# A change to a kernel

A Trainium2 kernel in raw Bass. Each change is traced through the code before it is run; then its result is given, and at the end why.

## The inputs

From the reference program:

~~~python
D_MODEL = 1024
BATCH = 1
SEQ = 1024
DEPTH = 1
DEC_BATCH = 8
DEC_SEQ = 4
PAST_LEN = 4096
PAGE_SIZE = 128
N_HEADS = 8
HEAD_DIM = 64
N_KV_HEADS = 2
N_IDX_HEADS = 4
IDX_DIM = 64
CONV_DIM = 512
CONV_WIDTH = 3
D_FF = 2816
N_META = 16
TOPK_MAX = 256
TOPK_FRACTION = 4
Q_BLOCK = 128
ROPE_THETA = 500000.0
ROPE_FRACTION = 4
NORM_EPS = 1e-6
kernel_name = "dsa_shortconv_gated_hybrid_step"
_drawn_inputs = setup_inputs
def setup_inputs(seed: int = 0) -> dict:
    key = jax.random.key(seed)
    ks = jax.random.split(key, 24)
    n_pages = PAST_LEN // PAGE_SIZE
    n_used = DEC_BATCH * n_pages
    n_pool = n_used + n_used // 4
    f32 = jnp.float32
    nrm = lambda k, shp, s: jax.random.normal(k, shp, f32) * s
    page_table = jax.random.permutation(ks[0], n_pool)[:n_used].reshape(DEC_BATCH, n_pages).astype(jnp.int32)
    return {
        "x_prompt": nrm(ks[1], (BATCH, SEQ, D_MODEL), 1.0),
        "x_sample": nrm(ks[2], (DEC_BATCH, DEC_SEQ, D_MODEL), 1.0),
        "cache_k": nrm(ks[3], (DEPTH, n_pool, PAGE_SIZE, N_KV_HEADS, HEAD_DIM), 1.0),
        "cache_v": nrm(ks[4], (DEPTH, n_pool, PAGE_SIZE, N_KV_HEADS, HEAD_DIM), 1.0),
        "cache_kidx": nrm(ks[5], (DEPTH, n_pool, PAGE_SIZE, IDX_DIM), 1.0),
        "state_conv": nrm(ks[6], (DEPTH, DEC_BATCH, CONV_WIDTH - 1, CONV_DIM), 1.0),
        "state_ffn_conv": nrm(ks[7], (DEPTH, DEC_BATCH, CONV_WIDTH - 1, D_FF), 1.0),
        "page_table": page_table,
        "meta_tokens": nrm(ks[8], (N_META, D_MODEL), 1.0),
        "w_in": nrm(ks[9], (DEPTH, D_MODEL, _proj_width()), D_MODEL ** -0.5),
        "w_pa": nrm(ks[10], (DEPTH, N_HEADS * HEAD_DIM, D_MODEL), (N_HEADS * HEAD_DIM) ** -0.5),
        "w_pb": nrm(ks[11], (DEPTH, CONV_DIM, D_MODEL), CONV_DIM ** -0.5),
        "w_o": nrm(ks[12], (DEPTH, D_MODEL, D_MODEL), D_MODEL ** -0.5),
        "conv_w": nrm(ks[13], (DEPTH, CONV_WIDTH, CONV_DIM), CONV_WIDTH ** -0.5),
        "norm1": 1.0 + nrm(ks[14], (DEPTH, D_MODEL), 0.01),
        "norm2": 1.0 + nrm(ks[15], (DEPTH, D_MODEL), 0.01),
        "ffn_up": nrm(ks[16], (DEPTH, D_MODEL, 2 * D_FF), D_MODEL ** -0.5),
        "ffn_conv_w": nrm(ks[17], (DEPTH, CONV_WIDTH, D_FF), CONV_WIDTH ** -0.5),
        "ffn_down": nrm(ks[18], (DEPTH, D_FF, D_MODEL), D_FF ** -0.5),
        "norm_final": 1.0 + nrm(ks[19], (D_MODEL,), 0.01),
    }
def setup_inputs(seed=0):
    import zlib
    import numpy as np
    out = dict(_drawn_inputs(seed))
    spreads = {}
    factors = {'norm1': 4.08,
     'norm2': 32.346,
     'norm_final': 32.218,
     'cache_k': 4.153,
     'cache_v': 4.668,
     'cache_kidx': 4.337}
    for name, (base, spread) in spreads.items():
        noise = np.random.default_rng([zlib.crc32(name.encode()), seed]).standard_normal(out[name].shape)
        drawn = base * np.exp(spread * noise) if base else spread * noise
        out[name] = __import__('jax').numpy.asarray(drawn.astype(out[name].dtype))
    for name, factor in factors.items():
        out[name] = (out[name] * factor).astype(out[name].dtype)
    return out
~~~

## The kernel

This version passes the check below. Parts that the changes do not touch are left out, as marked.

~~~python
import numpy as np
import concourse.bass as bass
from concourse import mybir
from contextlib import ExitStack
F32 = mybir.dt.float32
F32R = mybir.dt.float32r
BF16 = mybir.dt.bfloat16
U8 = mybir.dt.uint8
I32 = mybir.dt.int32
U32 = mybir.dt.uint32
ACT = mybir.ActivationFunctionType
ALU = mybir.AluOpType
AX = mybir.AxisListType
D = 1024
SEQ = 1024
META = 16
TP = SEQ + META
NB, DS = 8, 4
NS = NB * DS
# ... lines 20 to 24 left out
TW = 3 * CH
KB = D // 128
H, HD, NKV, G = 8, 64, 2, 4
NIH = 4
# ... lines 29 to 35 left out
NEG = -3.0e38
BIG = 1.0e30
QC, KC, VC, QIC, KIC, WIC = 0, 512, 640, 768, 1024, 1088
CBC, CCC, CXC, GAC, GBC = 1092, 1604, 2116, 2628, 3652
PW = 4676
NT = 9
ROWS = [128] * 8 + [TOK - 1024]
QROWS = [128] * 8 + [TP - 1024]
NK = [min(128 * (i + 1), TP) for i in range(NT)]
# ... lines 45 to 51 left out
MOFF = []
# ... lines 53 to 57 left out
SQ = PAST // 4
SSW = SQ + NS
NSEL = NT - QB0 + 1
RUN = 8
GATHER = 128 * RUN
NGA = PAST // GATHER
PPG = GATHER // PAGE
GRP = 512
NGRP = PAST // GRP
# ... lines 67 to 76 left out
    R1 = R0 + KB * TW * 4
    W = R1 + 2 * KB * TW * 4
    C = W + 9 * 4096
# ... lines 80 to 82 left out
class At:
    def __init__(self, nc, at, end):
        self.nc, self.at, self.end = nc, at, end
    def __call__(self, name, shape, dtype=F32):
        size = {F32: 4, F32R: 4, BF16: 2, I32: 4, U32: 4, U8: 1}[dtype]
        for s in shape[1:]:
            size *= s
        t = self.nc.alloc_sbuf_tensor_at(name, shape, dtype, offset=self.at)
        self.at += (size + 31) // 32 * 32
        assert self.at <= self.end, (name, self.at, self.end)
        return t
# ... lines 94 to 100 left out
        self.eng, self.sem, self.n = eng, sem, 0
# ... lines 102 to 109 left out
def after(eng, sem, n):
    if isinstance(n, int):
        if n > 0:
            eng.wait_ge(sem, n)
    else:
        eng.wait_ge(sem, n)
def chunks(n, size=512):
    return [(a, min(size, n - a)) for a in range(0, n, size)]
# ... lines 118 to 128 left out
        self.ss, self.mean, self.root, self.inv = (by_token[:, x, :] for x in range(4))
        self.place = c("place_bf16", [128, 2, 128], BF16)
        self.identb = c("ident_bf16", [128, 128], BF16)
        self.rows = c("gather_rows", [128, NB * NGA], U32)
# ... lines 133 to 156 left out
    def flat(self, bank, n, rows=128):
        return self.ps[:].rearrange("p b c -> p (b c)")[0:rows, 512 * bank:512 * bank + n]
def tri(ap):
    return ap.rearrange("p (c n) -> p c n", c=3)
def split_product(pe, core, out_set, kblocks, wh, wl, bh, bl, rows=128, before=None):
    last = None
# ... lines 163 to 173 left out
    half = HD // 8
# ... lines 175 to 204 left out
    inv = np.power(500000.0, -np.arange(half) * 2.0 / rot).astype(np.float32)
# ... lines 206 to 223 left out
    rows = [r2(f"x_rows{s}", [128, D]) for s in range(3)]
# ... lines 225 to 232 left out
        sem = Sems(nc, ctx, "ld")
# ... lines 234 to 236 left out
        turned, small_turned, copied, zeroed = sem("turned"), sem("small_turned"), sem("copied"), sem("zeroed")
        saved, small_copied, squared, ss_ok = sem("saved"), sem("small_copied"), sem("squared"), sem("ss_ok")
        ins = core.i
        parts = [len(x_rows(ins, t)) for t in range(NT)]
        x_count = [16 * sum(parts[t % 3:t + 1:3]) for t in range(NT)]
        ident = core.c["ident"]
# ... lines 243 to 348 left out
        last = pe.matmul(core.flat(7, 16, ROWS[t])[:, t:t + 1], total[:, 128 * t:128 * t + ROWS[t]],
                         core.c["ones"][:, 0:1], start=True, stop=True)
# ... lines 351 to 356 left out
def norm_stage(nc, core, which, name, ahead, total=None):
# ... lines 358 to 360 left out
    sem = Sems(nc, None, name)
    summed, taken, rooted, own, spread = sem("summed"), sem("taken"), sem("rooted"), sem("own"), sem("spread")
    diagonal, scaled, hi, lo_even, lo_odd = sem("diagonal"), sem("scaled"), sem("hi"), sem("lo_even"), sem("lo_odd")
    spread_out = core.flat(3, TOK)
    def low(eng, k):
        eng.wait_ge(hi, k + 1)
        eng.tensor_tensor(core.al[:, k, 0:TOK], y[k][:], core.ah[:, k, 0:TOK].bitcast(F32), ALU.subtract)\
            .then_inc(lo_odd if k % 2 else lo_even, 1)
# ... lines 369 to 397 left out
                dve.tensor_scalar(diag[0:n, t, :], core.c["ident"][0:n, :], core.inv[0:n, t:t + 1], None, ALU.mult)\
# ... lines 399 to 416 left out
    def __init__(self, core, sem, free, start=0):
        self.core, self.free, self.start = core, free, start
        self.arrived = [sem(f"w_arrived{s}") for s in range(3)]
        self.hi_done, self.lo_done = sem("w_hi"), sem("w_lo")
        self.pieces = [0, 0, 0]
    def fetch(self, sp, n, slot, pieces):
        after(sp, self.lo_done, n - 2)
        for (a, b, m), src in pieces:
            dst = self.core.wr[slot][:, a:b].rearrange("p (k m) -> p k m", m=m)
            sp.dma_start(dst, src).then_inc(self.arrived[slot], 16)
    def hi(self, act, n, slot, arrived, used, width=1024):
        act.wait_ge(self.arrived[slot], arrived)
        after(act, used, self.free(n))
        act.activation(self.core.wh[slot][:, 0:width], self.core.wr[slot][:, 0:width], ACT.Copy)\
            .then_inc(self.hi_done, 1)
    def lo(self, eng, n, slot, width=1024):
        eng.wait_ge(self.hi_done, n + 1)
        eng.tensor_tensor(self.core.wl[slot][:, 0:width], self.core.wr[slot][:, 0:width],
                          self.core.wh[slot][:, 0:width].bitcast(F32), ALU.subtract).then_inc(self.lo_done, 1)
    def product(self, pe, n, slot, out_set, kblocks=KB, bh=None, bl=None, m=128, at=0, before=None):
        core = self.core
# ... lines 438 to 448 left out
        for n, (_, pieces) in enumerate(self.loads):
# ... lines 450 to 452 left out
    def hi(self, act, n):
        if n < len(self.loads):
            self.w.hi(act, n, n, 16 * len(self.loads[n][1]), None, self.loads[n][0])
    def lo(self, eng, n):
        if n < len(self.loads):
            self.w.lo(eng, n, n, self.loads[n][0])
# ... lines 459 to 462 left out
    sem = Sems(nc, None, "ix")
# ... lines 464 to 482 left out
    sem = Sems(nc, None, "ff")
# ... lines 484 to 488 left out
class Heads:
    def __init__(self, nc):
# ... lines 491 to 502 left out
        self.mask = c("mask", [128, MW], BF16)
# ... lines 504 to 509 left out
        self.row = [d(f"row{u}", [128, TW + 2]) for u in range(6)]
        self.junk = [d(f"count_junk{u}", [128, SSW], U8) for u in range(2)]
        self.count = d("count", [128, NSEL])
# ... lines 513 to 522 left out
        self.after_search = d.at
        self.bh = nc.alloc_sbuf_tensor_at("b_hi", [128, CB, TW], F32R, offset=Map.R0)
        self.raw = [nc.alloc_sbuf_tensor_at(f"raw_qkv{u}", [128, TW], F32, offset=Map.R0 + 4320 * u) for u in range(6)]
        e = At(nc, Map.R1 + 22528, Map.W)
        self.kqh = [e(f"kq_hi{u}", [128, TW], F32R) for u in range(1 + G)]
        self.kql = [e(f"kq_lo{u}", [128, TW], F32R) for u in range(1 + G)]
        self.bl = nc.alloc_sbuf_tensor_at("b_lo", [128, CB, TW], F32R, offset=Map.R0 + CB * TW * 4)
    def part(self, i):
        if i == NSEL - 1:
            return self.ss[:]
        qb = QB0 + i
        return self.s[0:QROWS[qb], SOFF[qb]:SOFF[qb] + NK[qb]]
    def rows(self, i):
        return 128 if i == NSEL - 1 else QROWS[QB0 + i]
def index_stage(nc, core, hd, w, acc_ready, following):
    r = At(nc, hd.behind_scores, Map.END)
    rot = [core.kit[:], core.qit[:, 0, :], core.qit[:, 1, :]]
    raw = [nc.alloc_sbuf_tensor_at(f"raw{u}", [128, TW], F32, offset=Map.R0 + 3 * 4320 + u * 4320) for u in range(3)]
# ... lines 541 to 544 left out
    kqh = [r(f"index_hi{u}", [128, TW], F32R) for u in range(2)]
    kql = [r(f"index_lo{u}", [128, TW], F32R) for u in range(2)]
    kqh.append(nc.alloc_sbuf_tensor_at("index_hi2", [128, TW], F32R, offset=Map.R0 + 3 * 4320))
    kql.append(nc.alloc_sbuf_tensor_at("index_lo2", [128, TW], F32R, offset=Map.R0 + 4 * 4320))
    with ExitStack() as ctx:
        sem = Sems(nc, ctx, "ix")
# ... lines 551 to 553 left out
        turned, keys_copied, stored = sem("turned"), sem("keys_copied"), sem("stored")
        scored, relued, summed, masked = sem("scored"), sem("relued"), sem("summed"), sem("masked")
        swapped, hi, lo, doubled = sem("swapped"), sem("hi"), sem("lo"), sem("doubled")
        blocks = range(QB0, NT)
        def bank(m):
            pair, odd = m // 2, m % 2
            return 3 * odd if m >= NIH * (NT - 1 - QB0) else 4 * (pair % 2) + 2 * odd
        with nc.Block() as block:
            @block.sync
            def _(sp):
                following.fetch(sp)
                sp.wait_ge(raw_copied, 1)
                sp.dma_start(raw[0][HD:128, :], raw[0][0:HD, :]).then_inc(doubled, 16)
                sp.wait_ge(roped, 3)
                for j in range(2):
                    for half in range(2):
                        for to in range(2):
                            sp.dma_start(core.qis[64 * to:64 * to + 64, 2 * j + half, :],
                                         core.qit[64 * half:64 * half + 64, j, TP:TOK]).then_inc(swapped, 16)
# ... lines 573 to 730 left out
    src = core.i["cache_kidx"].rearrange("a n (s q) d -> (a n s) (q d)", q=RUN)
# ... lines 732 to 734 left out
        sem = Sems(nc, ctx, "sx")
        gathered = [sem(f"gathered{s}") for s in range(ring)]
        turned, copied_a, copied_d = sem("turned"), sem("copied_a"), sem("copied_d")
# ... lines 738 to 831 left out
        self.core, self.hd, self.dve = core, hd, dve
        self.own, self.counted, self.folded = own, counted, folded
        self.at = 0
    def link(self, ins):
        ins.then_inc(self.own, 1)
        self.at = self.at + 1
# ... lines 838 to 840 left out
        hd = self.hd
# ... lines 842 to 855 left out
        hd, last = self.hd, NSEL - 1
# ... lines 857 to 862 left out
        hd, dve = self.hd, self.dve
# ... lines 864 to 886 left out
        hd = self.hd
# ... lines 888 to 891 left out
        hd = self.hd
# ... lines 893 to 916 left out
        sem = Sems(nc, ctx, "gt")
# ... lines 918 to 929 left out
        first = [CCC, CXC, CBC]
# ... lines 931 to 1192 left out
def rope_stage(nc, core, hd):
    r1 = At(nc, Map.R1, Map.R1 + 22528)
# ... lines 1195 to 1197 left out
    raw = [hd.raw[0], *hd.raw[2:]]
    dst = [hd.k[:], *(hd.q[:, g, :] for g in range(G))]
    count = len(raw)
    with ExitStack() as ctx:
        sem = Sems(nc, ctx, "ro")
# ... lines 1203 to 1208 stand in the diff
            if u == 0:
                eng.scalar_tensor_tensor(hd.kql[u][:], dst[u], -1.0, hd.kqh[u][:].bitcast(F32), ALU.mult, ALU.subtract)
            else:
                eng.tensor_tensor(hd.kql[u][:], dst[u], hd.kqh[u][:].bitcast(F32), ALU.subtract)
        def turn(pe, src, turned, copied):
            for i in range(3):
                if i == 2:
                    pe.wait_ge(copied, 1)
                if i < 2:
                    for t in range(4):
                        last = pe.transpose(core.flat(6 + i, 512)[:, 128 * t:128 * t + 128],
                                            src[:, 512 * i + 128 * t:512 * i + 128 * t + 128], core.c["ident"])
                else:
                    pe.transpose(core.flat(6, 128, ROWS[8]), src[:, 1024:TOK], core.c["ident"])
                    last = pe.transpose(core.flat(6, 256, NS)[:, 128:256], src[:, TP:TOK], core.c["ident"])
                last.then_inc(turned, 1)
        def untwist(act, turned, copied, dst, samples):
            for i in range(2):
                act.wait_ge(turned, i + 1)
                act.activation(dst[:, 4 * i:4 * i + 4, :].rearrange("p t d -> p (t d)"), core.flat(6 + i, 512), ACT.Copy)\
                    .then_inc(copied, 1)
            act.wait_ge(turned, 3)
            act.activation(dst[0:ROWS[8], 8, :], core.flat(6, 128, ROWS[8]), ACT.Copy)
            act.activation(samples, core.flat(6, 256, NS)[:, 128:256], ACT.Copy).then_inc(copied, 1)
        with nc.Block() as block:
# ... lines 1234 to 1248 left out
            def _(act):
# ... lines 1250 to 1257 left out
                ins.then_inc(v_hi, 1)
                untwist(act, k_turned, k_copied, k_out, s_out[:])
            @block.gpsimd
            def _(pool):
                for u in range(count):
                    pool.tensor_tensor(dst[u], raw[u][:], core.c["cos"], ALU.mult).then_inc(cosined, 1)
# ... lines 1264 to 1269 left out
            def _(dve):
                dve.memset(hd.qs[:].rearrange("p b n -> p (b n)"), 0.0).then_inc(zeroed, 1)
                for u in range(count):
# ... lines 1273 to 1278 left out
                    dve.tensor_tensor(dst[u], dst[u], tmp[u % 2][:], ALU.add).then_inc(roped, 1)
# ... lines 1280 to 1285 left out
                dve.wait_ge(roped, count)
# ... lines 1287 to 1292 left out
            def _(sp):
                def store(out, rows, samples, copied):
                    sp.wait_ge(copied, 3)
                    prompt = core.o[f"{out}_prompt"][0, 0].rearrange("t v d -> t (v d)")
                    sp.dma_start(prompt[0:1024].rearrange("(t p) d -> p t d", p=128), rows[:, 0:8, :]).then_inc(stored, 16)
# ... lines 1298 to 1316 stand in the diff
    got = [r0(f"gathered_kv{x}", [128, RUN * 128]) for x in range(4)]
    got.append(r2("gathered_kv4", [128, RUN * 128]))
    pt_new = r2("new_probs_turned", [NS, 128])
    got.append(nc.alloc_sbuf_tensor_at("gathered_kv5", [128, RUN * 128], F32, offset=hd.v_at))
    tail = At(nc, hd.end + 2 * NT * 128 * 4, Map.END)
    got.append(tail("gathered_kv6", [128, RUN * 128]))
    o_sb = tail("sample_values", [128, 128])
    got.append(r1("gathered_kv7", [128, RUN * 128]))
    freed = At(nc, (Map.C + 4 * CONSTS["cos"][0] + 31) // 32 * 32, Map.C + 4 * CONST_W)
# ... lines 1326 to 1400 stand in the diff
    def diagonal(sg, v):
        p = slice(64 * v, 64 * v + 64)
        src = core.flat(6, 128)[p, :].rearrange("p (b v g t) -> p v g b t", b=4, v=NKV, g=G)[:, v]
        a = TP + 16 * sg
        return raw[p, :, a:a + 16].rearrange("p g (b t) -> p g b t", t=DS), src
# ... lines 1406 to 1438 stand in the diff
                    after(pe, s_result, sg)
# ... lines 1440 to 1446 left out
                elif x < 25:
                    r, what = divmod(x - 1, 3)
# ... lines 1449 to 1474 left out
                elif VT0 <= x < ITEMS - 1:
                    grp, what = divmod(x - VT0, 2)
# ... lines 1477 to 1502 left out
                        last.then_inc(s_valued, 1)
# ... lines 1504 to 1537 stand in the diff
                    r, what = divmod(x - 1, 3)
                    if what < 2:
                        act.wait_ge(keys_turned, 2 * (NGRP * sg + r) + what + 1)
                        act.wait_ge(s_logits, (NGRP + 1) * sg + r + 1)
                        act.activation(kt[:, 2 * what, :], core.flat(6, 512), ACT.Copy).then_inc(kt_a, 1)
                elif x == 25:
                    act.wait_ge(topped, sg + 1)
                    act.activation(sp_[:], sp_[:], ACT.Exp, bias=stop_[:, sg:sg + 1], accum_out=ssum[:, sg:sg + 1])\
                        .then_inc(s_exped, 1)
                elif VT0 <= x < ITEMS - 1:
                    grp, what = divmod(x - VT0, 2)
                    done = (NGRP + 1) * sg + grp
                    if what == 0:
                        act.wait_ge(p_turned, done + 1)
                        if grp >= 2:
                            act.wait_ge(s_valued, done - 1)
                        if grp < NGRP:
                            act.activation(pt[grp % 2][:].rearrange("p s n -> p (s n)"), core.flat(6, 512), ACT.Copy)\
                                .then_inc(p_copied, 1)
                        else:
                            act.activation(pt_new[:], core.flat(6, 128, NS), ACT.Copy).then_inc(p_copied, 1)
                    elif grp == NGRP:
                        act.wait_ge(s_valued, done + 1)
                        act.wait_ge(s_inverted, sg + 1)
                        after(act, o_turned, sg)
                        act.activation(o_sb[:], core.flat(7, 128), ACT.Copy, scale=sinv[:, sg:sg + 1]).then_inc(o_copied, 1)
                elif x == ITEMS - 1:
                    act.wait_ge(o_turned, sg + 1)
                    for v in range(NKV):
# ... lines 1567 to 1612 stand in the diff
                slot, grp = 4 * (m % 2) + b4, y % 4
# ... lines 1614 to 1618 left out
            def gathers(y):
                sg, x = divmod(y, ITEMS)
                r, what = divmod(x - 1, 3)
# ... lines 1622 to 1632 left out
            for m in range(2):
# ... lines 1634 to 1659 stand in the diff
                    dve.wait_ge(s_logits, (NGRP + 1) * sg + 1)
                    dve.tensor_scalar(sp_[:, PAST:PAST + NS], core.flat(6, NS), 1.0, NEG, ALU.mult, ALU.max,
                                      accum_out=tops[:, NGRP:NGRP + 1]).then_inc(s_kept, 1)
                elif x < 25:
                    r, what = divmod(x - 1, 3)
                    if what < 2:
                        dve.wait_ge(keys_turned, 2 * (NGRP * sg + r) + what + 1)
                        dve.wait_ge(s_logits, (NGRP + 1) * sg + r + 1)
                        dve.tensor_copy(kt[:, 2 * what + 1, :], core.flat(7, 512)).then_inc(kt_d, 1)
                    else:
                        dve.wait_ge(s_logits, (NGRP + 1) * sg + r + 2)
                        dve.tensor_scalar(sp_[:, GRP * r:GRP * r + GRP], core.flat(6, 512), 1.0, NEG, ALU.mult, ALU.max,
                                          accum_out=tops[:, r:r + 1]).then_inc(s_kept, 1)
                elif x == 25:
                    dve.wait_ge(s_kept, (NGRP + 1) * (sg + 1))
                    dve.tensor_reduce(stop_[:, sg:sg + 1], tops[:], AX.X, ALU.max, negate=True).then_inc(topped, 1)
# ... lines 1676 to 1716 stand in the diff
    mb = [r2(f"mix_b_in{s}", [128, TW]) for s in range(2)]
    part = [r2(f"gated{s}", [128, TW]) for s in range(2)]
# ... lines 1719 to 1724 left out
        at = g2 if k < EARLY else g1
# ... lines 1726 to 1742 left out
    rows = [last2(f"y_rows{x}", [128, D]) for x in range(5)]
# ... lines 1744 to 1753 left out
    sem = Sems(nc, None, "mf")
# ... lines 1755 to 1764 left out
    conv, conv_ok, silued, padded = sem("conv"), sem("conv_ok"), sem("silued"), sem("padded")
# ... lines 1766 to 1770 left out
    turned, out_a, out_d = sem("y_turned"), sem("y_out_a"), sem("y_out_d")
# ... lines 1772 to 2286 left out
    core = Core(nc, ins, outs)
    core.hd = Heads(nc)
    hd = core.hd
# ... lines 2290 to 2314 left out
    ins = {name: nc.dram_tensor(f"in_{name}", list(a.shape), I32 if name == "page_table" else F32,
                                kind="ExternalInput").ap() for name, a in arrays.items()}
# ... lines 2317 to 2321 left out
~~~

## The check

Each version is built for the chip and then run in the instruction-level simulator with its race detector on. The run must end, and the outputs must be finite and agree with the reference within bounds. A version can fail by a data race, a semaphore race, a deadlock, NaN or inf, wrong values, a read of memory that it has not written, or a refusal by the build. The simulator fills memory that was never written with NaN and refuses most reads of bytes that still belong to an earlier tile.

## Change 1, to the kernel above

~~~diff
--- before.py
+++ after.py
@@ -1203,6 +1203,7 @@
         partner, sined, cosined, roped = sem("partner"), sem("sined"), sem("cosined"), sem("roped")
         v_turned, v_copied, k_turned, k_copied = sem("v_turned"), sem("v_copied"), sem("k_turned"), sem("k_copied")
         stored, zeroed, hi, v_hi = sem("stored"), sem("zeroed"), sem("hi"), sem("v_hi")
+        mask_rows = sem("mask_rows")
         v_parts = [(slice(0, 128), slice(0, NT - 1)), (slice(0, QROWS[-1]), slice(NT - 1, NT))]
         def low(eng, u):
             eng.wait_ge(hi, u + 1)
@@ -1298,19 +1299,27 @@
                     sp.dma_start(prompt[1024:TP], rows[0:QROWS[8], 8, :]).then_inc(stored, 16)
                     sp.dma_start(core.o[f"{out}_sample"][0].rearrange("b s v d -> (b s) (v d)"), samples)\
                         .then_inc(stored, 16)
+                last_mask = hd.mask[:, MOFF[NT - 1]:MOFF[NT - 1] + TP]
+                for g in range(1, G):
+                    n = QROWS[NT - 1]
+                    sp.dma_start(last_mask[n * g:n * g + n, :], last_mask[0:n, :]).then_inc(mask_rows, 16)
                 store("v", hd.v, hd.vs[:], v_copied)
                 store("k", k_out, s_out[:], k_copied)
                 sp.wait_ge(stored, 96)
+                sp.wait_ge(mask_rows, 16 * (G - 1))
 def attention_stage(nc, core, hd, ahead):
-    steps, group_pairs = NT * H, NT * H // 2
     core.rh = nc.alloc_sbuf_tensor_at("attention_hi", [128, G, TW], F32R, offset=Map.R0)
     core.rl = nc.alloc_sbuf_tensor_at("attention_lo", [128, G, TW], F32R, offset=Map.R0 + G * TW * 4)
     raw = nc.alloc_sbuf_tensor_at("attention", [128, G, TW], F32, offset=Map.R0 + G * TW * 4)
+    LASTQ, STEPS = NT - 1, 1 + G * (NT - 1)
     r1 = At(nc, Map.R1, Map.R1 + 22528)
     probs = [r1(f"probs{x}", [128, TP]) for x in range(4)]
-    top, sums, inv = (r1(name, [128, steps]) for name in ("row_min", "sums", "inverse_sums"))
+    top, sums = (r1(name, [128, 2 * STEPS]) for name in ("row_min", "sums"))
     tops, stop_, ssum, sinv = (r1(n, [128, w]) for n, w in (
         ("sample_maxima", NGRP + 1), ("sample_top", 2), ("sample_sums", 2), ("sample_inverse", 2)))
+    behind = At(nc, Map.R1 + 22528 + 2 * (1 + G) * 4320, Map.W)
+    inv = behind("inverse_sums", [128, G, NKV, 64])
+    last_q = [behind(f"last_queries{x}", [128, G, 16], F32R) for x in range(2)]
     r0 = At(nc, Map.R0, Map.R0 + G * TW * 4)
     r2 = At(nc, Map.R2, Map.R2 + 4 * TW * 4 + 4 * TP)
     sp_ = r2("sample_probs", [128, PAST + NS])
@@ -1326,75 +1335,77 @@
     pt_at = freed.at
     kt = freed("keys_turned", [128, 4, GRP])
     pt = [nc.alloc_sbuf_tensor_at(f"sample_probs_turned{x}", [128, 4, 128], F32, offset=pt_at + 2048 * x) for x in range(2)]
-    wide = NT * 2 * 128 * 4
-    ph = [nc.alloc_sbuf_tensor_at(f"probs_turned_hi{x}", [128, NT, 2, 128], F32R, offset=Map.W + 2 * wide * x) for x in range(2)]
-    pl = [nc.alloc_sbuf_tensor_at(f"probs_turned_lo{x}", [128, NT, 2, 128], F32R, offset=Map.W + 2 * wide * x + wide)
-          for x in range(2)]
-    pr = [nc.alloc_sbuf_tensor_at(f"probs_turned{x}", [128, NT, 2, 128], F32, offset=Map.W + 2 * wide * x + wide)
-          for x in range(2)]
-    slim = NT * 2 * 16 * 4
-    at = Map.C - 4 * slim
-    lph = [nc.alloc_sbuf_tensor_at(f"last_turned_hi{x}", [128, NT, 2, 16], F32R, offset=at + 2 * slim * x) for x in range(2)]
-    lpl = [nc.alloc_sbuf_tensor_at(f"last_turned_lo{x}", [128, NT, 2, 16], F32R, offset=at + 2 * slim * x + slim)
-           for x in range(2)]
-    lpr = [nc.alloc_sbuf_tensor_at(f"last_turned{x}", [128, NT, 2, 16], F32, offset=at + 2 * slim * x + slim)
-           for x in range(2)]
+    q_hi = nc.alloc_sbuf_tensor_at("kq_hi_all", [128, 1 + G, 1080], F32R, offset=Map.R1 + 22528)
+    q_lo = nc.alloc_sbuf_tensor_at("kq_lo_all", [128, 1 + G, 1080], F32R, offset=Map.R1 + 22528 + (1 + G) * 4320)
+    def turned_buffers(name, at, size, tiles, n):
+        shape = [128, tiles, NKV, n]
+        return [tuple(nc.alloc_sbuf_tensor_at(f"{name}{what}{x}", shape, kind, offset=at + size * (2 * x + half))
+                      for what, half, kind in (("_hi", 0, F32R), ("_lo", 1, F32R), ("", 1, F32))) for x in range(2)]
+    SHORT = 2
+    last_buffers = turned_buffers("last_turned", Map.W, 9216, NT, G * 16)
+    buffers = turned_buffers("probs_turned", Map.W, 9216, NT - 1, 128)
+    short_buffers = turned_buffers("short_turned", Map.C - 8192, 2048, SHORT, 128)
     keys = core.i["cache_k"].rearrange("a n (s q) v d -> (a n s) (q v d)", q=RUN)
     values_ = core.i["cache_v"].rearrange("a n (s q) v d -> (a n s) (q v d)", q=RUN)
     ident, place = core.c["ident"], core.place[:]
-    T_LAG, FULL = 3, 4 * (NT - 1)
     ITEMS = 46
     VT0 = 27
-    LAST_ITEM = 8 * NT - 2
+    PARTS = 4
+    FREED = 1 + G * (LASTQ - SHORT)
     sem = Sems(nc, None, "at")
-    logits, masked, exped, normed = sem("logits"), sem("masked"), sem("exped"), sem("normed")
-    inverted, turned, t_copied, hi, lo = sem("inverted"), sem("turned"), sem("t_copied"), sem("hi"), sem("lo")
-    valued, r_ok, padded, split_hi = sem("valued"), sem("r_ok"), sem("padded"), sem("split_hi")
+    logits, masked, exped, turned, t_copied = sem("logits"), sem("masked"), sem("exped"), sem("turned"), sem("t_copied")
+    hi, lo, valued, evicted = sem("hi"), sem("lo"), sem("valued"), sem("evicted")
+    inverted, spread, normed, packed = sem("inverted"), sem("spread"), sem("normed"), sem("packed")
+    padded, split_hi = sem("padded"), sem("split_hi")
     gathered = [sem(f"gathered{x}") for x in range(8)]
     keys_turned, kt_a, kt_d, s_logits, s_kept = (
         sem("keys_turned"), sem("kt_a"), sem("kt_d"), sem("sample_logits"), sem("sample_kept"))
     topped, s_exped, s_inverted = sem("sample_topped"), sem("sample_exped"), sem("sample_inverted")
     p_turned, p_copied, s_valued, o_copied, o_turned, s_result = (
         sem("p_turned"), sem("p_copied"), sem("s_valued"), sem("o_copied"), sem("o_turned"), sem("s_result"))
-    def of(i):
-        qb, h = divmod(i, H)
-        return qb, h // G, h % G
-    def bank(i):
-        return 0 if of(i)[0] == NT - 1 else 2 * (i % 2)
-    def pieces(j):
-        qb = of(j)[0]
-        if qb < 4:
-            return [(range(0, qb + 1), 128)]
-        if qb < NT - 1:
-            return [(range(0, 4), 128), (range(4, qb + 1), 128)]
-        return [(range(0, qb), 128), (range(qb, qb + 1), NK[qb] - 128 * qb)]
-    before = [0]
-    for j in range(steps):
-        before.append(before[-1] + len(pieces(j)))
-    def piece(j, x):
-        tiles, rows = pieces(j)[x]
-        qb = of(j)[0]
-        n, pair = QROWS[qb], j // 2
-        src = core.flat(4, len(tiles) * n, rows).rearrange("p (k n) -> p k n", n=n)
-        where = (slice(0, rows), slice(tiles[0], tiles[-1] + 1), j % 2, slice(0, n))
-        three = (ph, pl, pr) if qb < NT - 1 else (lph, lpl, lpr)
-        return (src, *(t[pair % 2][where] for t in three))
-    def turning(i):
-        return i - T_LAG if T_LAG <= i < steps + T_LAG else -1
-    def values_due(i):
-        if i == 2 * FULL + 3:
-            return FULL - 1
-        pair = (i - 6) // 2
-        return pair if i % 2 == 0 and 0 <= pair < group_pairs and pair != FULL - 1 else -1
-    weight = [(0 if i < 5 else max(2.2, 0.4 * (of(i)[0] + 1))) for i in range(steps)]
+    def block_of(s):
+        return LASTQ if s == 0 else LASTQ - 1 - (s - 1) // G
+    def rows_of(s):
+        return G * QROWS[LASTQ] if s == 0 else 128
+    def end_of(b):
+        return G * b
+    def first_bank(s, v):
+        return (5 if s == 0 else 2) * v
+    def pieces(s):
+        qb = block_of(s)
+        if qb == LASTQ:
+            return [((0,), range(8), 128), ((1,), range(8), 128), ((0, 1), range(8, 9), QROWS[LASTQ])]
+        if qb < 2:
+            return [((0, 1), range(qb + 1), 128)]
+        runs = [range(0, qb + 1)] if qb < 4 else [range(0, 4), range(4, qb + 1)]
+        return [((v,), run, 128) for v in range(NKV) for run in runs]
+    count = [0]
+    for s in range(STEPS):
+        count.append(count[-1] + len(pieces(s)))
+    def buffers_of(s):
+        return (last_buffers if s == 0 else buffers if block_of(s) >= SHORT else short_buffers)[s % 2]
+    def piece(s, x):
+        heads, tiles, rows = pieces(s)[x]
+        n, v = rows_of(s), slice(heads[0], heads[-1] + 1)
+        src = core.flat(4, len(heads) * len(tiles) * n, rows)\
+            .rearrange("p (k v n) -> p k v n", v=len(heads), n=n)
+        return (src, *(t[0:rows, tiles[0]:tiles[-1] + 1, v, :] for t in buffers_of(s)))
+    def block_ended(t, lag):
+        return (t - lag) // G if 0 <= t - lag < STEPS and (t - lag) % G == 0 else -1
+    def columns(b):
+        qb = LASTQ - b
+        return slice(128 * qb, 128 * qb + QROWS[qb])
+    weight = [1.0 for t in range(STEPS)]
+    FIRST_ITEM, LAST_ITEM = 2, 31
+    weight = [w if FIRST_ITEM <= t < LAST_ITEM else 0 for t, w in enumerate(weight)]
     due = [0]
-    for i in range(steps):
-        for part in range(2):
-            share = (sum(weight[:i]) + (part + 1) * weight[i] / 2) / sum(weight[:LAST_ITEM])
-            due.append(min(2 * ITEMS, int(2 * ITEMS * share)))
-    def items(i, part):
-        at = 2 * i + part
-        return range(due[at], due[at + 1]) if i < steps else range(0)
+    for t in range(STEPS):
+        for part in range(PARTS):
+            share = (sum(weight[:t]) + (part + 1) * weight[t] / PARTS) / sum(weight)
+            due.append(min(2 * ITEMS, int(2 * ITEMS * share + 1e-6)))
+    def items(t, part):
+        at = PARTS * t + part
+        return range(due[at], due[at + 1]) if t < STEPS else range(0)
     def half(r, s):
         a = 128 * (4 * (r % 2) + s)
         return slice(a, a + 128)
@@ -1406,33 +1417,61 @@
     with nc.Block() as block:
         @block.sync
         def _(sp):
-            sp.wait_ge(valued, FULL)
+            sp.wait_ge(valued, FREED)
             ahead.fetch(sp)
         @block.tensor
         def _(pe):
-            def turn(j, x):
-                n = QROWS[of(j)[0]]
-                tiles, rows = pieces(j)[x]
-                pe.wait_ge(normed, j + 1)
-                after(pe, t_copied, before[j] + x)
+            def turn(s, x):
+                heads, tiles, rows = pieces(s)[x]
+                n, a = rows_of(s), 0
+                pe.wait_ge(exped, 2 * s + heads[-1] + 1)
+                after(pe, t_copied, count[s] + x)
                 for k in tiles:
-                    a = n * (k - tiles[0])
-                    last = pe.transpose(core.flat(4, 512, rows)[:, a:a + n], probs[j % 4][0:n, 128 * k:128 * k + rows],
-                                        ident[0:n, 0:n])
+                    for v in heads:
+                        last = pe.transpose(core.flat(4, 512, rows)[:, a:a + n],
+                                            probs[2 * (s % 2) + v][0:n, 128 * k:128 * k + rows], ident[0:n, 0:n])
+                        a += n
                 last.then_inc(turned, 1)
-            def values(pair):
-                qb = pair // 4
-                n = QROWS[qb]
-                p_hi, p_lo = (ph[pair % 2], pl[pair % 2]) if qb < NT - 1 else (lph[pair % 2], lpl[pair % 2])
-                pe.wait_ge(lo, before[2 * pair + 2])
-                after(pe, r_ok, pair)
+            def score(s):
+                qb = block_of(s)
+                n, q = rows_of(s), slice(128 * qb, 128 * qb + QROWS[qb])
+                after(pe, masked, 2 * s)
+                if s == 0:
+                    pe.wait_ge(packed, 2)
+                for a, width in chunks(NK[qb]):
+                    for x, (half, ks) in enumerate(((0, hd.kqh), (0, hd.kql), (1, hd.kqh))):
+                        for v in range(NKV):
+                            p = slice(64 * v, 64 * v + 64)
+                            mine = last_q[half][p, :, :].rearrange("p g q -> p (g q)") if s == 0 else                                 (hd.kqh, hd.kql)[half][1 + (s - 1) % G][p, q]
+                            last = pe.matmul(core.flat(first_bank(s, v), NK[qb], n)[:, a:a + width], mine,
+                                             ks[0][p, a:a + width], start=(x == 0), stop=(x == 2))
+                last.then_inc(logits, 1)
+            def values(s):
+                qb = block_of(s)
+                n = rows_of(s)
+                p_hi, p_lo, _ = buffers_of(s)
+                pe.wait_ge(lo, count[s + 1])
+                after(pe, evicted, s)
+                if s and (s - 1) % G == 0:
+                    pe.wait_ge(normed, (s - 1) // G + 1)
                 for k in range(qb + 1):
                     rows = min(128, NK[qb] - 128 * k)
                     for x, (a, b) in enumerate(((hd.vh, p_hi), (hd.vh, p_lo), (hd.vl, p_hi))):
-                        last = pe.matmul(core.flat(5, 2 * n).rearrange("p (g n) -> p g n", g=2),
-                                         a[0:rows, k, :], b[0:rows, k, :, 0:n],
-                                         start=(k == 0 and x == 0), stop=(k == qb and x == 2))
+                        last = pe.matmul(core.flat(5, NKV * n).rearrange("p (v n) -> p v n", v=NKV),
+                                         a[0:rows, k, :], b[0:rows, k, :, :], start=(k == 0 and x == 0),
+                                         stop=(k == qb and x == 2))
                 last.then_inc(valued, 1)
+            def spread_inverses(b, bank):
+                n = rows_of(end_of(b))
+                pe.wait_ge(inverted, b + 1)
+                if bank == 5:
+                    pe.wait_ge(evicted, end_of(b) + 1)
+                else:
+                    pe.wait_ge(masked, 2 * STEPS)
+                for g in range(G if b else 1):
+                    last = pe.transpose(core.flat(bank, 512)[:, n * g:n * g + n],
+                                        inv[0:n, g, :, :].rearrange("p v d -> p (v d)"), ident[0:n, 0:n])
+                last.then_inc(spread, 1)
             def sample_item(y):
                 sg, x = divmod(y, ITEMS)
                 if x == 0:
@@ -1504,34 +1543,43 @@
                 elif x == ITEMS - 1:
                     pe.wait_ge(o_copied, sg + 1)
                     pe.transpose(core.flat(6, 128), o_sb[:], ident).then_inc(o_turned, 1)
-            for i in range(steps + 5):
-                if values_due(i) >= 0:
-                    values(values_due(i))
-                j = turning(i)
-                if j >= 0:
-                    turn(j, 0)
-                for y in items(i, 0):
+            for t in range(STEPS + 2):
+                s = t - 1
+                if 0 <= s < STEPS:
+                    turn(s, 0)
+                    if block_ended(t, 3) >= 0:
+                        spread_inverses(block_ended(t, 3), 5)
+                for y in items(t, 0):
                     sample_item(y)
-                if i < steps:
-                    qb, v, g = of(i)
-                    n, p = QROWS[qb], slice(64 * v, 64 * v + 64)
-                    after(pe, masked, i if qb == NT - 1 else i - 1)
-                    for a, width in chunks(NK[qb]):
-                        for x, (q, k) in enumerate(((hd.kqh, hd.kqh), (hd.kqh, hd.kql), (hd.kql, hd.kqh))):
-                            last = pe.matmul(core.flat(bank(i), NK[qb], n)[:, a:a + width],
-                                             q[1 + g][p, 128 * qb:128 * qb + n], k[0][p, a:a + width],
-                                             start=(x == 0), stop=(x == 2))
-                    last.then_inc(logits, 1)
-                if j >= 0 and len(pieces(j)) > 1:
-                    turn(j, 1)
-                for y in items(i, 1):
-                    sample_item(y)
+                if t < STEPS:
+                    score(t)
+                if t == STEPS + 1:
+                    spread_inverses(NT - 1, 2)
+                if t >= 2:
+                    values(t - 2)
+                for x in range(1, PARTS):
+                    if 0 <= s < STEPS and x < len(pieces(s)):
+                        turn(s, x)
+                    for y in items(t, x):
+                        sample_item(y)
         @block.scalar
         def _(act):
-            def high(j, x):
-                act.wait_ge(t_copied, before[j] + x + 1)
-                _, p_hi, _, p_raw = piece(j, x)
+            def high(s, x):
+                act.wait_ge(t_copied, count[s] + x + 1)
+                _, p_hi, _, p_raw = piece(s, x)
                 act.activation(p_hi, p_raw, ACT.Copy).then_inc(hi, 1)
+            def evict(s):
+                qb, n = block_of(s), rows_of(s)
+                act.wait_ge(valued, s + 1)
+                for v in range(NKV):
+                    p = slice(64 * v, 64 * v + 64)
+                    src = core.flat(5, NKV * n)[p, n * v:n * v + n]
+                    if s == 0:
+                        dst, src = raw[p, :, columns(0)], src.rearrange("p (g q) -> p g q", g=G)
+                    else:
+                        dst = raw[p, (s - 1) % G, 128 * qb:128 * qb + n]
+                    ins = act.activation(dst, src, ACT.Copy)
+                ins.then_inc(evicted, 1)
             def sample_item(y):
                 sg, x = divmod(y, ITEMS)
                 if 0 < x < 25:
@@ -1567,46 +1615,44 @@
                         dst, src = diagonal(sg, v)
                         ins = act.activation(dst, src, ACT.Copy)
                     ins.then_inc(s_result, 1)
-            for i in range(steps + 5):
-                j = turning(i)
-                if j >= 0:
-                    high(j, 0)
-                for y in items(i, 0):
+            act.activation(last_q[0][:], q_hi[:, 1:1 + G, 128 * LASTQ:TP], ACT.Copy).then_inc(packed, 1)
+            for t in range(STEPS + 2):
+                s = t - 1
+                if 0 <= s < STEPS:
+                    high(s, 0)
+                for y in items(t, 0):
                     sample_item(y)
-                if i < steps:
-                    qb = of(i)[0]
-                    row = probs[i % 4][0:QROWS[qb], 0:NK[qb]]
-                    act.wait_ge(masked, i + 1)
-                    act.activation(row, row, ACT.Exp, scale=-1.0, bias=top[0:QROWS[qb], i:i + 1],
-                                   accum_out=sums[0:QROWS[qb], i:i + 1]).then_inc(exped, 1)
-                if j >= 0 and len(pieces(j)) > 1:
-                    high(j, 1)
-                pair = values_due(i)
-                if pair >= 0:
-                    qb, v, g = of(2 * pair)
-                    n, p = QROWS[qb], slice(64 * v, 64 * v + 64)
-                    act.wait_ge(valued, pair + 1)
-                    act.activation(raw[p, g:g + 2, 128 * qb:128 * qb + n],
-                                   core.flat(5, 2 * n)[p, :].rearrange("p (g n) -> p g n", g=2), ACT.Copy).then_inc(r_ok, 1)
-                for y in items(i, 1):
-                    sample_item(y)
-                if i >= steps + 1:
-                    g = i - steps - 1
-                    if g == 0:
-                        act.wait_ge(r_ok, FULL)
+                if t < STEPS:
+                    n, k = rows_of(t), NK[block_of(t)]
+                    for v in range(NKV):
+                        row, x = probs[2 * (t % 2) + v][0:n, 0:k], 2 * t + v
+                        act.wait_ge(masked, x + 1)
+                        act.activation(row, row, ACT.Exp, scale=-1.0, bias=top[0:n, x:x + 1],
+                                       accum_out=sums[0:n, x:x + 1]).then_inc(exped, 1)
+                if t >= 2:
+                    evict(t - 2)
+                for x in range(1, PARTS):
+                    if 0 <= s < STEPS and x < len(pieces(s)):
+                        high(s, x)
+                    for y in items(t, x):
+                        sample_item(y)
+                if STEPS - 4 <= t < STEPS - 1:
+                    ahead.hi(act, t - (STEPS - 4))
+                if t in (STEPS - 1, STEPS):
+                    if t == STEPS - 1:
+                        act.wait_ge(normed, NT - 1)
                         act.wait_ge(s_valued, 2 * (NGRP + 1))
-                    act.activation(core.rh[:, g, 0:1024], raw[:, g, 0:1024], ACT.Copy).then_inc(split_hi, 1)
-                    if g < 3:
-                        ahead.hi(act, g)
-            act.wait_ge(r_ok, group_pairs)
-            act.wait_ge(s_result, 2)
-            act.wait_ge(padded, 1)
-            act.activation(core.rh[:, :, 1024:TW], raw[:, :, 1024:TW], ACT.Copy).then_inc(split_hi, 1)
+                        act.wait_ge(s_result, 2)
+                        act.wait_ge(padded, 1)
+                    for g in range(2 * (t - STEPS + 1), 2 * (t - STEPS + 1) + 2):
+                        act.activation(core.rh[:, g, 128:TW], raw[:, g, 128:TW], ACT.Copy).then_inc(split_hi, 1)
+            act.wait_ge(normed, NT)
+            act.activation(core.rh[:, :, 0:128], raw[:, :, 0:128], ACT.Copy).then_inc(split_hi, 1)
         @block.gpsimd
         def _(pool):
-            def low(j, x):
-                pool.wait_ge(hi, before[j] + x + 1)
-                _, p_hi, p_lo, p_raw = piece(j, x)
+            def low(s, x):
+                pool.wait_ge(hi, count[s] + x + 1)
+                _, p_hi, p_lo, p_raw = piece(s, x)
                 pool.tensor_tensor(p_lo, p_raw, p_hi.bitcast(F32), ALU.subtract).then_inc(lo, 1)
             def gather(m, b4):
                 sg, y = divmod(m, 8)
@@ -1634,26 +1680,41 @@
                 for b4 in range(4):
                     gather(m, b4)
             pool.memset(raw[:, :, TOK:TW], 0.0).then_inc(padded, 1)
-            for i in range(steps + 5):
-                j = turning(i)
-                for part in range(2):
-                    if j >= 0 and part < len(pieces(j)):
-                        low(j, part)
-                    for y in items(i, part):
+            for t in range(STEPS + 2):
+                s = t - 1
+                for x in range(PARTS):
+                    if 0 <= s < STEPS and x < len(pieces(s)):
+                        low(s, x)
+                    for y in items(t, x):
                         gathers(y)
-            pool.wait_ge(valued, group_pairs)
-            for n in range(3):
+            ahead.lo(pool, 0)
+            pool.wait_ge(valued, STEPS)
+            for n in range(1, 3):
                 ahead.lo(pool, n)
             for slot in range(8):
                 pool.wait_ge(gathered[slot], 16 * 8)
         @block.vector
         def _(dve):
-            def copy(j, x):
-                pair = j // 2
-                dve.wait_ge(turned, before[j] + x + 1)
-                after(dve, valued, FULL if pair in (FULL, FULL + 1) else pair - 1)
-                src, _, _, p_raw = piece(j, x)
+            def copy(s, x):
+                dve.wait_ge(turned, count[s] + x + 1)
+                after(dve, valued, max(s - 1, 0))
+                src, _, _, p_raw = piece(s, x)
                 dve.tensor_copy(p_raw, src).then_inc(t_copied, 1)
+            def invert(b):
+                s = end_of(b)
+                n = rows_of(s)
+                first, heads = (0, 1) if b == 0 else (2 * (s - G + 1), G)
+                dve.wait_ge(exped, 2 * s + 2)
+                after(dve, spread, b)
+                mine = sums[0:n, first:first + NKV * heads].rearrange("p (g v) -> p g v", v=NKV)
+                dve.reciprocal(inv[0:n, 0:heads, :, :], mine.unsqueeze(3).broadcast_to([n, heads, NKV, 64]))                    .then_inc(inverted, 1)
+            def norm(b, bank):
+                n = rows_of(end_of(b)) if b else QROWS[LASTQ]
+                dve.wait_ge(spread, b + 1)
+                dve.wait_ge(evicted, end_of(b) + 1)
+                mine = raw[:, :, columns(b)]
+                dve.tensor_tensor(mine, mine, core.flat(bank, G * n).rearrange("p (g q) -> p g q", g=G), ALU.mult)\
+                    .then_inc(normed, 1)
             def sample_item(y):
                 sg, x = divmod(y, ITEMS)
                 if x == 0:
@@ -1676,41 +1737,43 @@
                 elif x == VT0:
                     dve.wait_ge(s_exped, sg + 1)
                     dve.reciprocal(sinv[:, sg:sg + 1], ssum[:, sg:sg + 1]).then_inc(s_inverted, 1)
-            for i in range(steps + 5):
-                j = turning(i)
-                if j >= 0:
-                    copy(j, 0)
-                for y in items(i, 0):
+            last_cols = slice(128 * LASTQ, TP)
+            dve.tensor_copy(last_q[1][:], q_lo[:, 1:1 + G, last_cols]).then_inc(packed, 1)
+            for t in range(STEPS + 2):
+                s = t - 1
+                if 0 <= s < STEPS:
+                    copy(s, 0)
+                    if block_ended(t, 3) >= 0:
+                        norm(block_ended(t, 3), 5)
+                for y in items(t, 0):
                     sample_item(y)
-                if i < steps:
-                    qb = of(i)[0]
-                    n, k = QROWS[qb], NK[qb]
-                    dve.wait_ge(logits, i + 1)
-                    if i >= 4:
-                        dve.wait_ge(turned, before[i - 3])
-                    dve.tensor_tensor_reduce(out=probs[i % 4][0:n, 0:k], in0=core.flat(bank(i), k, n),
-                                             in1=hd.mask[0:n, MOFF[qb]:MOFF[qb] + k], scale=1.0, scalar=-NEG,
-                                             op0=ALU.add, op1=ALU.min, accum_out=top[0:n, i:i + 1]).then_inc(masked, 1)
-                if j >= 0 and len(pieces(j)) > 1:
-                    copy(j, 1)
-                if 0 <= i - 1 < steps:
-                    y = i - 1
-                    qb = of(y)[0]
-                    n = QROWS[qb]
-                    row = probs[y % 4][0:n, 0:NK[qb]]
-                    dve.wait_ge(exped, y + 1)
-                    dve.reciprocal(inv[0:n, y:y + 1], sums[0:n, y:y + 1]).then_inc(inverted, 1)
-                    dve.wait_ge(inverted, y + 1)
-                    dve.tensor_scalar(row, row, inv[0:n, y:y + 1], None, ALU.mult).then_inc(normed, 1)
-                for y in items(i, 1):
-                    sample_item(y)
-                if i >= steps + 1:
-                    g = i - steps - 1
-                    dve.wait_ge(split_hi, g + 1)
-                    dve.tensor_tensor(core.rl[:, g, 0:1024], raw[:, g, 0:1024], core.rh[:, g, 0:1024].bitcast(F32),
-                                      ALU.subtract)
+                if t < STEPS:
+                    qb = block_of(t)
+                    n, k = rows_of(t), NK[qb]
+                    dve.wait_ge(logits, t + 1)
+                    if t >= 2:
+                        dve.wait_ge(turned, count[t - 1])
+                    for v in range(NKV):
+                        x = 2 * t + v
+                        dve.tensor_tensor_reduce(out=probs[2 * (t % 2) + v][0:n, 0:k],
+                                                 in0=core.flat(first_bank(t, v), k, n),
+                                                 in1=hd.mask[0:n, MOFF[qb]:MOFF[qb] + k], scale=1.0, scalar=-NEG,
+                                                 op0=ALU.add, op1=ALU.min, accum_out=top[0:n, x:x + 1]).then_inc(masked, 1)
+                for x in range(1, PARTS):
+                    if 0 <= s < STEPS and x < len(pieces(s)):
+                        copy(s, x)
+                    for y in items(t, x):
+                        sample_item(y)
+                if block_ended(t, 1) >= 0:
+                    invert(block_ended(t, 1))
+                if t in (STEPS - 1, STEPS):
+                    for g in range(2 * (t - STEPS + 1), 2 * (t - STEPS + 1) + 2):
+                        dve.wait_ge(split_hi, g + 1)
+                        dve.tensor_tensor(core.rl[:, g, 128:TW], raw[:, g, 128:TW], core.rh[:, g, 128:TW].bitcast(F32),
+                                          ALU.subtract)
+            norm(NT - 1, 2)
             dve.wait_ge(split_hi, G + 1)
-            dve.tensor_tensor(core.rl[:, :, 1024:TW], raw[:, :, 1024:TW], core.rh[:, :, 1024:TW].bitcast(F32), ALU.subtract)
+            dve.tensor_tensor(core.rl[:, :, 0:128], raw[:, :, 0:128], core.rh[:, :, 0:128].bitcast(F32), ALU.subtract)
 def mix_and_ffn_stage(nc, core, wm):
     r2 = At(nc, Map.R2, Map.END)
     sa = [r2(f"sig_a_in{s}", [128, TW]) for s in range(2)]
~~~

### Trace

1. Contents, in diff order.
- `rope_stage`: semaphore `mask_rows`; three DMAs copy mask rows 0:16 to 16:64.
- Attention buffers: `top` and `sums` become [128, 66]. `inv` and `last_q` go behind the kq tensors. Probability buffers sit at `Map.W`, with short ones at `Map.C - 8192`.
- Schedule: 33 steps (`STEPS = 1 + 4*8`), two heads per step. Semaphores `evicted`, `spread` and `packed` are new; `r_ok` goes.
- SP: fetch waits `valued` 25.
- PE: `turn` (bank 4), `score` (banks 0-3; 0-2 and 5-7 at step 0), `values` (bank 5), `spread_inverses` (bank 5 or 2).
- ACT: packing, exp, `evict`, split. Pool: `low`, weights. DVE: `copy`, mask, `invert`, `norm`, split.

2. Mask rows. QROWS[8] = 16, so destinations are rows 16:32, 32:48 and 48:64, disjoint from source 0:16. The Trainium skill's DMA page says that only the full count shows landed data; `sp.wait_ge(mask_rows, 48)` covers three increments of 16. Row 16g+q gets query q's mask, matching `p (g q)` in `last_q`. The earlier mask writers are in omitted lines.

3. Space. R1: four probs 16640, `top` and `sums` 288 each, then 64+32+32+32, and `gathered_kv7` 4096: 21472 of 22528. `behind` starts at R1+22528+43200 = R1+65728; W is R1+68736, leaving 3008. `inv` takes 2048 and the two `last_q` 256 each: 2560. TW*4 is 4296, which `At` rounds up to 4320, a multiple of 32, so `kq_hi_all` and `kq_lo_all` line up with the separate tensors.

4. Does packing precede use? ACT fills `last_q[0]`, DVE fills `last_q[1]`, each adding 1 to `packed`; PE waits 2 before score(0). Both outputs are F32R. Nothing waits for an intermediate value.

5. PSUM at step 0. Head 0 spans columns 0:1040 (banks 0-2), head 1 columns 2560:3600 (banks 5-7). score(1) waits `masked` 2, both heads read. It then uses banks 0-1 and 2-3. values(0), at t=2 in bank 5, follows that wait on PE. Sample items in banks 6/7 start at t=2, also behind it. Every later score(s) waits `masked` 2s. Bank 4 is touched by no score.

6. Do the pieces match? s=0: two of 8*64 = 512 columns, then 2*64 on 16 rows. qb=7: four pieces of 4*128. qb=3: two of 512. qb=1: one of 2*2*128 = 512. PARTS = 4 covers all. The PE fill order is tile outer, head inner, as in `(k v n)`. turn(s,x) waits `t_copied` count[s]+x before refilling bank 4.

7. Buffer reuse. copy(s) waits `valued` s-1, so values(s-2) ended, the last user of parity s%2. s=0 and s=2 share W under different shapes: copy(2) needs `valued` 1. Long buffers end at W+36864 = C. Short buffer 0 is W+28672..32768 and overlaps long buffer 1's low half (from W+27648), last used at s=23. Short buffer 0 is first written at s=26, after `valued` 25. Short buffer 1 begins at s=25 after `valued` 24, which includes values(23). Closed.

8. Probs reuse. At t, DVE waits `turned` count[t-1], all pieces of steps 0..t-2; t=2 waits 3. Those turns are issued on PE during t-1, so there is no cycle.

9. Normalisation. b=0: invert at t=1 reads sums columns 0,1 after `exped` 2. At t=3 PE waits `inverted` 1 and `evicted` 1, then transposes [64,128] into bank 5; DVE norm multiplies raw columns 1024:1040. values(1) waits `normed` 1 before reusing bank 5. b=1: invert at t=5 reads columns 2..9 for steps 1-4, after `spread` 1; spread and norm at t=7 after `evicted` 5; values(5) waits `normed` 2. b=7: t=31. b=8: invert at t=33, spread at t=34 into bank 2 after `masked` 66, norm after the loop with `evicted` 33. Transposed layout is partition (v d), column n, matching raw. `evict` splits partitions by head and takes columns n*v, the right diagonal block.

10. Deadlock? At trip t PE does turn, spread, items, score(t), values(t-2), remaining parts. values(t-2) needs `lo` count[t-1], which Pool issues in trip t-1, and `evicted` t-2, issued by ACT in t-1. ACT evict(t-2) comes after exp(t), whose mask step needs score(t), placed before values. DVE norm at t=3 sits after copy(2,0), mirroring PE's turn then spread. Sample items stand in the same slots on all engines; their omitted waits cannot be checked. The due table reaches 92 by t=30.

11. Does the split read unfinished raw? At t=32 ACT waits `normed` 8, `s_valued` 18, `s_result` 2 and `padded`; it takes columns 128:TW. Late evictions touch only columns 0:128. DVE subtracts in place after `split_hi` g+1. The remaining columns wait `normed` 9 and then `split_hi` 5. Norm 8 on DVE does not wait for ACT's final split, so no cycle appears.

12. Weight prefetch. SP waits `valued` 25, i.e. values 0..24, every long-buffer user. Short buffers occupy only the last 8192 bytes of the weight area. Pool runs `ahead.lo(pool, 0)` early and lo 1 and 2 only after `valued` 33, which suits an order wr, wh, wl with wl[1], wl[2] last; the allocation itself is left out. `ahead.hi` waits for the DMA's arrival, hence for `valued` 25.

13. Legality. Mask and norm each take one PSUM tensor input; the Trainium skill's PSUM page allows at most one for VectorE. Pool touches SBUF only. Matmul groups stay within one bank, and the two heads' interleaved groups use separate banks. F32R inputs to the packing copies are the less usual operand; the Trainium skill does not say they are refused.

14. Forecast. No fault was found. The riskiest access is the reuse of bank 5 between values, eviction and spread inverses, closed by `pe.wait_ge(evicted, end_of(b) + 1)` and `pe.wait_ge(normed, (s - 1) // G + 1)`. Residual risk lies in the unseen weight layout and in whatever occupies the R1 tail. A pass is expected.

Verdict before the run: it passes the check (chance of passing: 80 in 100).

### Result

The version read memory that it had not written, or went out of bounds.

~~~text
RuntimeError: Attempt to read data for sbuf tensor kq_lo_all_4996 (id: 170) accessed memory that's potentially conflicting with
  - kq_lo1_121 (line 90, 
~~~

## Trying a fix

The message refuses a read through `kq_lo_all` because its bytes may conflict with `kq_lo1`, the tensor allocated by `At` at line 90; its list is cut after that name. Change 1 allocates `q_hi` and `q_lo` over `hd.kqh` and `hd.kql`. The printed `rope_stage` code writes `hd.kql[u]`, so those bytes belong to the separate tensors. Nothing writes the new aliases before DVE copies `q_lo[:, 1:1 + G, last_cols]`. Matching addresses at 4320-byte spacing, as in step 3, do not transfer ownership. ACT has the same slip with `q_hi`. The repair here packs from the owning tensors, one copy per `g`, while keeping one `packed` increment per engine. Changing the readers leaves the source layout and the other users of those tensors intact, and makes both aliases unnecessary.

~~~diff
--- before.py
+++ after.py
@@ -1336,6 +1336,4 @@
     kt = freed("keys_turned", [128, 4, GRP])
     pt = [nc.alloc_sbuf_tensor_at(f"sample_probs_turned{x}", [128, 4, 128], F32, offset=pt_at + 2048 * x) for x in range(2)]
-    q_hi = nc.alloc_sbuf_tensor_at("kq_hi_all", [128, 1 + G, 1080], F32R, offset=Map.R1 + 22528)
-    q_lo = nc.alloc_sbuf_tensor_at("kq_lo_all", [128, 1 + G, 1080], F32R, offset=Map.R1 + 22528 + (1 + G) * 4320)
     def turned_buffers(name, at, size, tiles, n):
         shape = [128, tiles, NKV, n]
@@ -1616,5 +1614,7 @@
                         ins = act.activation(dst, src, ACT.Copy)
                     ins.then_inc(s_result, 1)
-            act.activation(last_q[0][:], q_hi[:, 1:1 + G, 128 * LASTQ:TP], ACT.Copy).then_inc(packed, 1)
+            for g in range(G):
+                ins = act.activation(last_q[0][:, g, :], hd.kqh[1 + g][:, 128 * LASTQ:TP], ACT.Copy)
+            ins.then_inc(packed, 1)
             for t in range(STEPS + 2):
                 s = t - 1
@@ -1739,5 +1739,7 @@
                     dve.reciprocal(sinv[:, sg:sg + 1], ssum[:, sg:sg + 1]).then_inc(s_inverted, 1)
             last_cols = slice(128 * LASTQ, TP)
-            dve.tensor_copy(last_q[1][:], q_lo[:, 1:1 + G, last_cols]).then_inc(packed, 1)
+            for g in range(G):
+                ins = dve.tensor_copy(last_q[1][:, g, :], hd.kql[1 + g][:, last_cols])
+            ins.then_inc(packed, 1)
             for t in range(STEPS + 2):
                 s = t - 1
~~~

Each packing read now uses the tensor that owns its bytes, and four 16-column copies fill each `last_q`. The last copy on each engine signals, so `packed` still reaches 2. This uses the same last-instruction signalling as `evict`, and no space is added. The early stop may have hidden a fault in the new probability buffers, the inverse spreading or the unseen weight layout, but the printed waits cover these uses. A pass is more likely than not. Chance of passing: 77 in 100.

The patched version passed the check.

The run confirms that packing from the owning tensors clears the refusal and that no later fault shows in the check; it was not run on a chip. No hunk was tested alone. The patch quiets the check: same bytes, same waits. It gives up the one-instruction packing on each engine. "the printed waits cover these uses" is too strong: the weight layout is left out, and no printed wait settles it.

## Why change 1 failed

The deciding rule is the check's, borne out by both runs: most reads of bytes that still belong to an earlier tile are refused, even at the right address, and the packing copies through the aliases were such reads. The passing kernel was protected because its score matmuls read `hd.kqh` and `hd.kql`, the names that own the data.

The addresses agree: five tensors at a 4320-byte pitch, columns 1024 to 1039 inside each. A chip would therefore read the intended values here, so only the checker objects; that is settled by the code's addresses, not run on a chip.

The trace in hindsight. Step 3 went wrong. It says that "`kq_hi_all` and `kq_lo_all` line up with the separate tensors", and treats equal addresses as enough. Step 4 then asks who fills `last_q`, but not who wrote its sources under the names `q_hi` and `q_lo`.

Step 7 says that the long buffers end at W+36864. That is the end of their four 9216-byte slots; each tensor takes 8 * 2 * 128 * 4 = 8192 bytes, so the last one ends at W+35840. The overlaps with the short buffers and their waits stand.

Step 13 looked at the packing copies only for their dtype. Step 14 wrongly concluded that no fault was found, and put the residual risk in the weight layout and the R1 tail.

To carry over. When a change allocates a second tensor over bytes that other tensors wrote, find a write under the new name before its first read; matching offsets do not satisfy a checker that tracks which tensor owns the bytes.
